# A change to a kernel

A Trainium2 kernel in raw Bass. Each change is traced through the code before it is run; then its result is given, and at the end why.

## The inputs

From the reference program:

~~~python
D_MODEL = 1024
BATCH = 1
SEQ = 512
DEPTH = 2
DEC_BATCH = 8
DEC_SEQ = 8
PAST_LEN = 256
PAGE_SIZE = 128
D_ATTN = D_MODEL // 2
ATTN_HEAD_DIM = 64
N_ATTN_HEADS = D_ATTN // ATTN_HEAD_DIM
ATTN_SCALE = ATTN_HEAD_DIM ** -0.5
D_REC = D_MODEL - D_ATTN
REC_EXPAND = 128
N_REC_HEADS = D_REC // REC_EXPAND
REC_DV = D_REC // N_REC_HEADS
REC_CHUNK = 64
D_FF = 4 * D_MODEL
DILATED_PATTERNS = ((128, 1), (512, 4), (2048, 16))
MAX_WINDOW = max(w for w, _ in DILATED_PATTERNS)
BAND_BLOCK = 128
NUM_BUCKETS = 32
MAX_DISTANCE = MAX_WINDOW
RMS_EPS = 1e-6
NEG_INF = -1e30
MIN_FORGET = 1e-30
IN_COLS = 4 * D_REC + 3 * D_ATTN
kernel_name = "hymba_hgrn2_dilated_swa_decoder_step"
_drawn_inputs = setup_inputs
def setup_inputs(seed: int = 0) -> dict:
    key = jax.random.key(seed)
    ks = jax.random.split(key, 18)
    f32 = jnp.float32
    nrm = lambda k, shape, scale: scale * jax.random.normal(k, shape, f32)
    win = min(MAX_WINDOW, PAST_LEN)
    return {
        "x_prompt": nrm(ks[0], (BATCH, SEQ, D_MODEL), 1.0),
        "x_sample": nrm(ks[1], (DEC_BATCH, DEC_SEQ, D_MODEL), 1.0),
        "state_hgrn": nrm(ks[2], (DEPTH, DEC_BATCH, N_REC_HEADS, REC_EXPAND, REC_DV), 0.5),
        "cache_k": nrm(ks[3], (DEPTH, DEC_BATCH, win, N_ATTN_HEADS, ATTN_HEAD_DIM), 1.0),
        "cache_v": nrm(ks[4], (DEPTH, DEC_BATCH, win, N_ATTN_HEADS, ATTN_HEAD_DIM), 1.0),
        "rel_bias": nrm(ks[5], (NUM_BUCKETS, N_ATTN_HEADS), 0.5),
        "lb_raw": nrm(ks[6], (DEPTH, D_REC), 0.5),
        "w_in": nrm(ks[7], (DEPTH, D_MODEL, IN_COLS), D_MODEL ** -0.5),
        "w_out": nrm(ks[8], (DEPTH, D_MODEL, D_MODEL), D_MODEL ** -0.5),
        "w_up": nrm(ks[9], (DEPTH, D_MODEL, D_FF), D_MODEL ** -0.5),
        "w_down": nrm(ks[10], (DEPTH, D_FF, D_MODEL), D_FF ** -0.5),
        "g_mix_pre": 1.0 + nrm(ks[11], (DEPTH, D_MODEL), 0.02),
        "g_mix_post": 1.0 + nrm(ks[12], (DEPTH, D_MODEL), 0.02),
        "g_mlp_pre": 1.0 + nrm(ks[13], (DEPTH, D_MODEL), 0.02),
        "g_mlp_post": 1.0 + nrm(ks[14], (DEPTH, D_MODEL), 0.02),
        "g_rec_out": 1.0 + nrm(ks[15], (DEPTH, D_REC), 0.02),
        "g_attn_out": 1.0 + nrm(ks[16], (DEPTH, D_ATTN), 0.02),
    }
def setup_inputs(seed=0):
    import zlib
    import numpy as np
    out = dict(_drawn_inputs(seed))
    spreads = {}
    factors = {'g_mix_post': 3.021,
     'g_mlp_pre': 3.179,
     'g_mlp_post': 9.603,
     'g_rec_out': 18.788,
     'g_attn_out': 10.838}
    for name, (base, spread) in spreads.items():
        noise = np.random.default_rng([zlib.crc32(name.encode()), seed]).standard_normal(out[name].shape)
        drawn = base * np.exp(spread * noise) if base else spread * noise
        out[name] = __import__('jax').numpy.asarray(drawn.astype(out[name].dtype))
    for name, factor in factors.items():
        out[name] = (out[name] * factor).astype(out[name].dtype)
    return out
~~~

## The kernel

This version passes the check below. Parts that the changes do not touch are left out, as marked.

~~~python
from contextlib import ExitStack, contextmanager
import numpy as np
import concourse.bass as bass
from concourse import mybir
F32 = mybir.dt.float32
F32R = mybir.dt.float32r
U8 = mybir.dt.uint8
ALU = mybir.AluOpType
ACT = mybir.ActivationFunctionType
AX = mybir.AxisListType
P = 128
DEPTH, D, FF = 2, 1024, 4096
TP, NB, TB = 512, 8, 8
TS = NB * TB
TT = TP + TS
HT = TT // 2
KC = D // P
HR, HA, DH = 4, 8, 64
HP = HA // 2
PAST = 256
CH = TP // P
NEG = -1.0e30
EPS = 1.0e-6
MIN_FORGET = 1.0e-30
WINDOWS = ((128, 1), (512, 4), (2048, 16))
NBUCKET, MAXDIST = 32, 2048
GC = 256
G_IN, G_OUT = 14, 4
NQ = 4
G_UP = G_DOWN = FF // NQ // GC
G_ALL = G_IN + G_OUT + NQ * (G_UP + G_DOWN)
BLK_OUT = 2 * G_IN
BLK_MLP = BLK_OUT + 2 * G_OUT
BLK_Q = 2 * (G_UP + G_DOWN)
B_I, B_F, B_Q, B_V, B_K, B_QA, B_G = 0, 4, 8, 12, 16, 20, 24
LEVELS = 8
S_LEVELS = 4
NREL = 640
N_PAR = 4 * KC + HR + HP
def rel_buckets(dist):
    exact = NBUCKET // 2
    d = np.maximum(dist, exact).astype(np.float32)
    large = exact + (np.log(d / exact) / np.float32(np.log(MAXDIST / exact)) * (NBUCKET - exact)).astype(np.int32)
    return np.where(dist < exact, dist, np.minimum(large, NBUCKET - 1))
def constants():
    eye = np.eye(P, dtype=np.float32)
    half = np.kron(np.eye(2), np.ones((DH, DH))).astype(np.float32)
# ... lines 48 to 65 left out
    def __init__(self, eng, sem):
        self.eng, self.sem, self.n = eng, sem, 0
    def __call__(self, ins):
        ins.then_inc(self.sem, 1)
        self.n = self.n + 1
    def wait(self):
        self.eng.wait_ge(self.sem, self.n)
    @contextmanager
    def loop(self, a, b, per):
        start = self.n
        with self.eng.Fori(a, b) as i:
            self.n = start + (i - a) * per
            yield i
        self.n = start + (b - a) * per
def build(nc, xT, w, par, lbr, relb, s0, kcT, vc, cst_d, msk_d, rel_d, yT, sp_o, kT_o, v_o, ss_o, rel_scr):
    ctx = ExitStack()
    at = [16512]
    def place(name, shape, dt=F32, offset=None):
        size = int(np.prod(shape[1:])) * (1 if dt == U8 else 4)
        if offset is None:
            offset = at[0]
            at[0] += (size + 31) // 32 * 32
        return nc.alloc_sbuf_tensor_at(name, list(shape), dt, offset=offset)
    FB = TT * 4
    x = place("x", [P, KC, TT])
    o_hh = at[0]
    hh = place("h_high", [P, KC, TT], F32R)
    o_hl = at[0]
    hl = place("h_rest", [P, KC, TT], F32R)
# ... lines 95 to 98 left out
    t2, t3 = place("t2", [P, TT]), place("t3", [P, TT])
    cst = place("cst", [P, 288])
    ones = place("ones", [P, P])
    masks = place("masks", [P, LEVELS, P], U8)
    ts_cache = place("ts_cache", [P, PAST])
    ts_new = place("ts_new", [P, HP, TS])
    qbig = place("qbig", [P, HP, NB * 64])
    prm = place("prm", [P, N_PAR])
    lb = place("lb", [P, DEPTH, HR])
    lbc = place("lbc", [P, 2, HR])
    eps = place("eps", [P, 1])
    mx = place("mx", [P, 2, 16])
    f_small = [place(f"f_tot{8 << i}", [P, HR, (TT if i == 0 else TP) // (8 << i)]) for i in range(5)]
    o_proj = at[0]
    proj = place("proj", [P, 28, TT])
    o_v = at[0]
    vt = place("v_tok", [P, CH + 1, 512])
    o_kb = at[0]
    kb = place("k_dec", [P, HR, TT])
    assert at[0] <= 229344, at[0]
    ident = cst[:, 0:P]
    half_ones = cst[:, P:2 * P]
    head_mask = cst[:, 256:264]
    tok_sel = cst[:, 264:280]
# ... lines 123 to 145 left out
    ps_s = place("probs_s", [P, PAST + TS], offset=o_reg[0])
    pts = place("probs_st", [P, 3 * P], offset=o_reg[2])
    mo = place("mo", [P, 512], offset=o_reg[3])
    acc = proj[:, 0:KC, :]
    uh = place("u_high", [P, KC, TT], F32R, offset=o_proj + 8 * FB)
    ul = place("u_rest", [P, KC, TT], F32R, offset=o_proj + 16 * FB)
    sqs = proj[:, 8:16, :]
    ssq, root, inv = proj[:, 16, :], proj[:, 17, :], proj[:, 18, :]
    ys = proj[:, 20:28, :]
    rel_sb = place("rel_sb", [P, HA, NREL], offset=o_proj)
    rel_r = place("rel_r", [P, NREL], offset=o_proj + 4 * HA * NREL)
    rel_l = place("rel_l", [P, HA], offset=o_proj + 4 * (HA + 1) * NREL)
    rel_w = place("rel_w", [P, HA, P], offset=o_proj + 4 * (HA + 1) * NREL + 32)
    masks_f = place("masks_f", [P, LEVELS, P], offset=o_proj + 4 * (HA + 1) * NREL + 32 + 4 * HA * P)
    ps = ctx.enter_context(nc.psum_tensor("ps", [P, 8, 512], F32))
    def sem(name):
        return ctx.enter_context(nc.semaphore(name))
    c_in, c_rel, c_tab, c_bias = sem("c_in"), sem("c_rel"), sem("c_tab"), sem("c_bias")
    c_mm, c_cp, c_set, c_lb, c_exp = sem("c_mm"), sem("c_cp"), sem("c_set"), sem("c_lb"), sem("c_exp")
    c_wide = sem("c_wide")
    with nc.Block() as block:
        @block.sync
        def _(sp):
            for dst, src in ((x[:], xT), (cst[:], cst_d), (masks_f[:], msk_d), (lb[:], lbr),
                             (rel_l[0:NBUCKET, :], relb), (rel_r[0:NBUCKET + 1, :], rel_d)):
                sp.dma_start(dst, src).then_inc(c_in, 16)
            sp.wait_ge(c_cp, 2 * HA)
            sp.dma_start(rel_scr.ap(), rel_sb[:]).then_inc(c_tab, 16)
            sp.wait_ge(c_tab, 16)
            sp.wait_ge(c_set, 1)
            for b in range(2):
                for h in range(HA):
                    r0 = 64 * b + TB * h
                    sp.dma_start(ts_cache[r0:r0 + TB, :],
                                 bass.AP(rel_scr, h * NREL + 255, [[HA * NREL - 1, TB], [1, PAST]])).then_inc(c_bias, 16)
                    for pair in range(HP):
                        c0 = TB * (2 * pair + b)
                        sp.dma_start(ts_new[r0:r0 + TB, pair, c0:c0 + TB],
                                     bass.AP(rel_scr, h * NREL + 511, [[HA * NREL - 1, TB], [1, TB]])).then_inc(c_bias, 16)
            sp.wait_ge(c_bias, 16 * 2 * HA * (1 + HP))
        @block.gpsimd
        def _(pool):
            for n, (tile, value) in enumerate(((ts_new[:], NEG), (qbig[:], 0.0), (ones[:], 1.0), (eps[:], EPS),
                                               (rel_l[NBUCKET:NBUCKET + 1, :], 1.0))):
                if n:
                    pool.wait_ge(c_set, n)
                nc.gpsimd.memset(tile, value).then_inc(c_set, 1)
        @block.tensor
        def _(pe):
            pe.wait_ge(c_in, 96)
            pe.wait_ge(c_wide, 1)
            for h in range(HA):
                for n, cols in enumerate((slice(0, 512), slice(512, NREL))):
                    if h >= 4:
                        pe.wait_ge(c_cp, 2 * (h - 4) + n + 1)
                    nc.tensor.matmul(ps[:, 2 * (h % 4) + n, 0:cols.stop - cols.start], rel_w[0:NBUCKET + 1, h, :],
                                     rel_r[0:NBUCKET + 1, cols], start=True, stop=True).then_inc(c_mm, 1)
        @block.scalar
        def _(act):
            act.wait_ge(c_lb, 2)
            nc.scalar.activation(lb[:], lb[:], ACT.Exp).then_inc(c_exp, 1)
        @block.vector
        def _(dve):
            own = Steps(dve, c_lb)
            dve.wait_ge(c_in, 96)
            dve.wait_ge(c_set, 5)
            nc.vector.tensor_copy(rel_w[0:NBUCKET + 1], rel_l[0:NBUCKET + 1, :].unsqueeze(2)
                                  .broadcast_to([NBUCKET + 1, HA, P])).then_inc(c_wide, 1)
            own(nc.vector.tensor_tensor(lbc[:, 0, :], lb[:, 0, :], lb[:, 1, :], ALU.max))
            own.wait()
            own(nc.vector.tensor_tensor(lb[:], lb[:], lbc[:, 0:1, :].broadcast_to([P, DEPTH, HR]), ALU.subtract))
            dve.wait_ge(c_exp, 1)
            own(nc.vector.tensor_tensor(lbc[:, 0, :], lb[:, 0, :], lb[:, 1, :], ALU.add))
            own.wait()
            own(nc.vector.reciprocal(lbc[:, 1, :], lbc[:, 0, :]))
            own.wait()
            own(nc.vector.tensor_tensor(lb[:], lb[:], lbc[:, 1:2, :].broadcast_to([P, DEPTH, HR]), ALU.mult))
            own.wait()
            own(nc.vector.tensor_tensor(lbc[:, 0, :], lb[:, 0, :], lb[:, 1, :], ALU.add))
            own.wait()
            own(nc.vector.tensor_tensor(lb[:, 1, :], lbc[:, 0, :], lb[:, 0, :], ALU.subtract))
            own.wait()
            own(nc.vector.memset(lb[:, 0, :], 0.0))
            own(nc.vector.tensor_copy(masks[:], masks_f[:]))
            for h in range(HA):
                for n, cols in enumerate((slice(0, 512), slice(512, NREL))):
                    dve.wait_ge(c_mm, 2 * h + n + 1)
                    nc.vector.tensor_copy(rel_sb[:, h, cols], ps[:, 2 * (h % 4) + n, 0:cols.stop - cols.start])\
                        .then_inc(c_cp, 1)
            own.wait()
            dve.wait_ge(c_cp, 2 * HA)
    lay = ["w_in0", "w_in1", "w_hi", "w_ready", "blk", "free", "prm_in",
           "sq", "ssq", "ms", "root", "inv", "scaled", "h_hi", "h_lo", "xr", "dv",
           "z_clamped", "e_f", "e_q", "e_g", "q_gated", "k_gated",
           "v_t", "v_there", "lv", "sc_set", "scs_set", "q_up", "k_up",
           "k_t", "k_there", "u_done", "st_done", "o_done", "o_there", "os_set",
# ... lines 242 to 245 left out
           "kc_in0", "kc_in1", "vc_in0", "vc_in1", "ss_done", "ss_max", "sp_exp", "sp_norm", "sp_t", "spt_there",
           "spv_done", "mo_set", "sel_done",
           "a_sq", "a_ms", "a_root", "a_scaled", "a_hi", "a_lo", "u_set",
           "st_out", "k_out", "v_out0", "v_out1"]
    S = {n: sem(n) for n in lay}
    nums = [S[n].num for n in lay]
    assert nums == list(range(nums[0], nums[0] + len(nums)))
    def pair_of(m, part=slice(0, P)):
        return ps[part, 2 * m:2 * m + 2, 0:HT]
    def halves(ap):
        return ap.rearrange("p (a t) -> p a t", a=2)
    with nc.Fori(0, DEPTH) as l:
        with nc.Block() as block:
            @block.sync
            def _(sp):
                def load(g, s):
                    sp.dma_start(raw[s][:].rearrange("p a b -> p (a b)"),
                                 w[bass.ds(l * G_ALL + g, 1)].rearrange("o p n -> p (o n)")).then_inc(S[f"w_in{s}"], 16)
                load(0, 0)
                load(1, 1)
                with sp.Fori(1, G_ALL // 2) as i:
                    for s in range(2):
                        sp.wait_ge(S["w_ready"], 2 * i + s - 1)
                        load(2 * i + s, s)
            @block.gpsimd
            def _(pool):
                def rest(a, b):
                    with pool.Fori(a, b) as i:
                        for s in range(2):
                            pool.wait_ge(S["w_hi"], 2 * i + s + 1)
                            nc.gpsimd.tensor_tensor(wlo[s][:], raw[s][:], whi[s][:].bitcast(F32),
                                                    ALU.subtract).then_inc(S["w_ready"], 1)
                rest(0, G_IN // 2 + 1)
                tot = [proj[:, B_F:B_F + HR, :], f2[:], f4[:]] + [f[:] for f in f_small]
                for lv in range(1, LEVELS):
                    h = 1 << (lv - 1)
                    wd = TT if h <= 4 else TP
                    for a in range(HR):
                        pool.wait_ge(S["lv"], 4 * lv + a + 1)
                        if lv > 1:
                            pool.wait_ge(S["k_up"], 2 * (4 * (lv - 2) + a + 1))
                        f = tot[lv - 1][:, a, 0:wd // h].rearrange("p (n two) -> p n two", two=2)
                        keys = kb[:, a, 0:wd].rearrange("p (n two h) -> p n two h", two=2, h=h)
                        n = wd // (2 * h)
                        nc.gpsimd.tensor_tensor(keys[:, :, 0, :], keys[:, :, 0, :],
                                                f[:, :, 1].unsqueeze(2).broadcast_to([P, n, h]),
                                                ALU.mult).then_inc(S["k_up"], 1)
                        nc.gpsimd.tensor_tensor(tot[lv][:, a, 0:n], f[:, :, 0], f[:, :, 1], ALU.mult).then_inc(S["k_up"], 1)
                pool.wait_ge(S["o_done"], HR)
                for a in range(HR):
                    if a >= 2:
                        pool.wait_ge(S["su_done"], a - 1)
                    nc.gpsimd.tensor_tensor(v_exp[a % 2][0:TS],
                                            vt[0:TS, CH, a * P:a * P + P].unsqueeze(1).broadcast_to([TS, NB, P]),
                                            seq_mask[0:TS].unsqueeze(2).broadcast_to([TS, NB, P]),
                                            ALU.mult).then_inc(S["v_wide"], 1)
                rest(G_IN // 2 + 1, G_ALL // 2)
            @block.scalar
            def _(act):
                def high(g, s, first=False):
                    act.wait_ge(S[f"w_in{s}"], 8 * (g - s) + 16)
                    if not first:
                        act.wait_ge(S["blk"], 2 * g - 2)
                    nc.scalar.activation(whi[s][:], raw[s][:], ACT.Copy).then_inc(S["w_hi"], 1)
                def norm_stats(k, src):
                    for c in range(KC):
                        if k == 2:
                            act.wait_ge(S["xr"], c + 1)
                        nc.scalar.activation(sqs[:, c, :], src[:, c, :], ACT.Square).then_inc(S["sq"], 1)
                    act.wait_ge(S["ms"], k + 1)
                    nc.scalar.activation(halves(root), ps[:, 4:6, 0:HT], ACT.Sqrt, bias=eps[:],
                                         scale=1.0 / D).then_inc(S["root"], 1)
                def h_high(k):
                    for c in range(KC):
                        act.wait_ge(S["scaled"], KC * k + c + 1)
                        nc.scalar.activation(hh[:, c, :], ys[:, c, :], ACT.Copy).then_inc(S["h_hi"], 1)
                act.dma_start(prm[:], par[bass.ds(l, 1)].rearrange("o p n -> p (o n)")).then_inc(S["prm_in"], 16)
                high(0, 0, True)
                high(1, 1, True)
                norm_stats(0, x)
                h_high(0)
                for seg in range(G_IN // 2):
                    high(2 * seg + 2, 0)
                    high(2 * seg + 3, 1)
                    if seg == 1:
                        act.wait_ge(S["z_clamped"], 1)
                        nc.scalar.activation(kb[:], proj[:, B_F:B_F + HR, :], ACT.Exp, scale=-1.0).then_inc(S["e_f"], 1)
                    if seg == 2:
                        act.wait_ge(S["free"], 2 + B_Q + HR)
# ... lines 335 to 339 left out
                def load_state(a):
                    act.dma_start(s_in[a % 2][:], s0[bass.ds(l * HR + a, 1)].rearrange("o p b v -> p (o b) v"))\
                        .then_inc(S[f"s0_in{a % 2}"], 16)
# ... lines 343 to 345 left out
                for t in range(CH + 1):
                    rows = P if t < CH else TS
                    act.wait_ge(S["v_t"], t + 1)
                    nc.scalar.activation(vt[0:rows, t, :], ps[0:rows, 4 + t % 4, :], ACT.Copy).then_inc(S["v_there"], 1)
                act.wait_ge(S["v_t"], CH + 1)
                act.dma_start(bias[0][:], bass.AP(rel_scr, 127, [[HA * NREL - 1, P], [NREL, HP], [1, TP]])).then_inc(S["b_in0"], 16)
                act.wait_ge(S["k_up"], 2 * HR * (LEVELS - 1))
                act.wait_ge(S["q_up"], HR * LEVELS)
                for a in range(HR):
                    act.wait_ge(S["k_t"], a + 1)
# ... lines 356 to 396 left out
                def load_kv(b):
                    s = b % 2
                    act.dma_start(kc[s][:], kcT[bass.ds(l * NB + b, 1)].rearrange("o p j n -> p (o j) n")).then_inc(S[f"kc_in{s}"], 16)
                    act.dma_start(vcs[s][:], vc[bass.ds(l * NB + b, 1)].rearrange("o p j n -> p (o j) n")).then_inc(S[f"vc_in{s}"], 16)
# ... lines 401 to 441 left out
                for a in range(HP):
                    if a:
                        act.wait_ge(S["a_lo"], a)
                    nc.scalar.activation(t1[:], ao[:, a, :], ACT.Square).then_inc(S["a_sq"], 1)
                    act.wait_ge(S["a_ms"], a + 1)
                    nc.scalar.activation(halves(t2[:]), ps[:, 6:8, 0:HT], ACT.Sqrt, bias=eps[:],
                                         scale=1.0 / DH).then_inc(S["a_root"], 1)
                    act.wait_ge(S["a_scaled"], a + 1)
                    nc.scalar.activation(hh[:, HR + a, :], t3[:], ACT.Copy).then_inc(S["a_hi"], 1)
                with act.Fori(G_IN // 2 + 1, (G_IN + G_OUT) // 2 + 1) as i:
                    for s in range(2):
                        high(2 * i + s, s)
                act.wait_ge(S["free"], 2 + BLK_MLP)
                act.wait_ge(S["k_out"], 16)
                norm_stats(1, acc)
                norm_stats(2, x)
                h_high(2)
                with act.Fori((G_IN + G_OUT) // 2 + 1, G_ALL // 2) as i:
                    for s in range(2):
                        high(2 * i + s, s)
                act.wait_ge(S["free"], 2 + 2 * G_ALL)
                norm_stats(3, acc)
                for out, n in (("st_out", 16), ("v_out0", 16), ("v_out1", 16), ("s_out0", 32), ("s_out1", 32)):
                    act.wait_ge(S[out], n)
            @block.tensor
            def _(pe):
                def gemm(first_group, groups, src_hi, src_lo, src_ready, value):
                    with pe.Fori(0, groups // 2) as i:
                        pe.wait_ge(S[src_ready], value)
                        for s in range(2):
                            pe.wait_ge(S["w_ready"], 2 * i + (first_group + s + 1))
                            for m in range(2):
                                cols = slice(m * P, m * P + P)
                                pe.wait_ge(S["free"], 4 * i + (2 * first_group + 2 * s + m + 1))
                                for c in range(KC):
                                    for n, (wt, act_) in enumerate(((wlo, src_hi), (whi, src_lo), (whi, src_hi))):
                                        for half in range(2):
                                            last = pe.matmul(ps[:, 2 * m + half, 0:HT], wt[s][:, c, cols],
                                                             act_[:, c, half * HT:half * HT + HT],
                                                             start=(c == 0 and n == 0), stop=(c == KC - 1 and n == 2))
                                last.then_inc(S["blk"], 1)
                def norm_sum(k):
                    pe.wait_ge(S["ssq"], (KC - 1) * (k + 1))
                    for half in range(2):
                        last = pe.matmul(ps[:, 4 + half, 0:HT], ones[:], ssq[:, half * HT:half * HT + HT], start=True, stop=True)
                    last.then_inc(S["ms"], 1)
                norm_sum(0)
                gemm(0, G_IN, hh, hl, "h_lo", KC)
                pe.wait_ge(S["free"], 2 + BLK_OUT)
                for t in range(CH + 1):
                    cols = P if t < CH else TS
# ... lines 493 to 635 left out
                    for half in range(2):
                        last = pe.matmul(ps[:, 6 + half, 0:HT], half_ones, t1[:, half * HT:half * HT + HT], start=True, stop=True)
                    last.then_inc(S["a_ms"], 1)
                gemm(G_IN, G_OUT, hh, hl, "a_lo", HP)
                norm_sum(1)
                norm_sum(2)
                with pe.Fori(0, NQ) as q:
                    g0 = q * (G_UP + G_DOWN) + (G_IN + G_OUT)
                    gemm(g0, G_UP, hh, hl, "h_lo", 2 * KC)
                    gemm(g0 + G_UP, G_DOWN, uh, ul, "u_set", q + 1)
                norm_sum(3)
            @block.vector
            def _(dve):
                own = Steps(dve, S["dv"])
                V = nc.vector
                def norm_apply(k, gains, post):
                    for c in range(1, KC):
                        dve.wait_ge(S["sq"], KC * k + c + 1)
                        if c > 1:
                            dve.wait_ge(S["ssq"], (KC - 1) * k + c - 1)
                        V.tensor_tensor(ssq, sqs[:, 0, :] if c == 1 else ssq, sqs[:, c, :], ALU.add).then_inc(S["ssq"], 1)
                    dve.wait_ge(S["root"], k + 1)
                    V.reciprocal(inv, root).then_inc(S["inv"], 1)
                    dve.wait_ge(S["inv"], k + 1)
                    src = acc if post else x
                    for c in range(KC + 1):
                        if c < KC:
                            V.scalar_tensor_tensor(ys[:, c, :], src[:, c, :], gains[:, c:c + 1], inv,
                                                   ALU.mult, ALU.mult).then_inc(S["scaled"], 1)
                        if c and post:
                            dve.wait_ge(S["scaled"], KC * k + c)
                            V.tensor_tensor(x[:, c - 1, :], x[:, c - 1, :], ys[:, c - 1, :], ALU.add).then_inc(S["xr"], 1)
                        elif c:
                            n = KC * (k // 2) + c
                            dve.wait_ge(S["h_hi"], n)
                            V.tensor_tensor(hl[:, c - 1, :], ys[:, c - 1, :], hh[:, c - 1, :].bitcast(F32),
                                            ALU.subtract).then_inc(S["h_lo"], 1)
                def sigmoid_parts(e):
                    own(V.tensor_scalar(e, e, 1.0, None, ALU.add))
                    own.wait()
                    own(V.reciprocal(e, e))
                    own.wait()
                V.memset(mx[:], 0.0).then_inc(S["free"], 2)
                own(V.tensor_copy(lbc[:, 0:1, :], lb[:, bass.ds(l, 1), :]))
                own.wait()
                own(V.tensor_scalar(lbc[:, 1, :], lbc[:, 0, :], -1.0, 1.0, ALU.mult, ALU.add))
                dve.wait_ge(S["prm_in"], 16)
                norm_apply(0, prm[:, 0:KC], False)
                zf, qq, gg = (proj[:, b0:b0 + HR, :] for b0 in (B_F, B_Q, B_G))
                for seg in range(G_IN // 2):
                    for k in range(4):
                        b = 4 * seg + k
                        dve.wait_ge(S["blk"], b + 1)
                        V.tensor_copy(halves(proj[:, b, :]), pair_of(k % 2)).then_inc(S["free"], 1)
                    if seg == 1:
                        dve.wait_ge(S["free"], 2 + 4 * (seg + 1))
# ... lines 692 to 782 left out
                    V.tensor_tensor(hl[:, a, :], t3[:], hh[:, a, :].bitcast(F32), ALU.subtract).then_inc(S["r_lo"], 1)
# ... lines 784 to 812 left out
                                            ALU.mult).then_inc(S["p_norm"], 1)
                dve.wait_ge(S["p_t"], 3 * HA)
                dve.wait_ge(S["pv_done"], HA)
                for p2 in range(HP):
                    m = mx[:, 0, :]
                    dve.wait_ge(S["ss_done"], p2 + 1)
                    V.tensor_tensor(ps_s[:, 0:PAST], ps[:, 0, 0:PAST], ts_cache[:], ALU.add).then_inc(S["ss_max"], 1)
                    V.tensor_tensor(ps_s[:, PAST:PAST + TS], ps[:, 0, PAST:PAST + TS], ts_new[:, p2, :],
                                    ALU.add).then_inc(S["ss_max"], 1)
                    dve.wait_ge(S["ss_max"], 4 * p2 + 2)
                    V.reduce_max(m[:, 0:1], ps_s[:], AX.X).then_inc(S["ss_max"], 1)
                    dve.wait_ge(S["ss_max"], 4 * p2 + 3)
                    V.tensor_scalar(m[:, 1:2], m[:, 0:1], -0.125, None, ALU.mult).then_inc(S["ss_max"], 1)
                    dve.wait_ge(S["sp_exp"], p2 + 1)
# ... lines 827 to 834 left out
                for a in range(HP):
# ... lines 836 to 840 left out
                    dve.wait_ge(S["a_hi"], a + 1)
                    dve.wait_ge(S["a_scaled"], a + 1)
                    V.tensor_tensor(hl[:, HR + a, :], t3[:], hh[:, HR + a, :].bitcast(F32), ALU.subtract).then_inc(S["a_lo"], 1)
                def leave(i, k, add, blocks):
                    dve.wait_ge(S["blk"], 4 * i + (k + 1) + blocks)
                    dst = acc[:, bass.ds(4 * i + k, 1), :].rearrange("p o (a t) -> p (o a) t", a=2)
                    if add:
                        V.tensor_tensor(dst, dst, pair_of(k % 2), ALU.add).then_inc(S["free"], 1)
                    else:
                        V.tensor_copy(dst, pair_of(k % 2)).then_inc(S["free"], 1)
                with dve.Fori(0, G_OUT // 2) as i:
                    for k in range(4):
                        leave(i, k, False, BLK_OUT)
                dve.wait_ge(S["free"], 2 + BLK_MLP)
                norm_apply(1, prm[:, KC:2 * KC], True)
                norm_apply(2, prm[:, 2 * KC:3 * KC], False)
                def up(q):
                    with own.loop(0, G_UP // 2, 3 * 4) as i:
                        for k in range(4):
                            b = q * BLK_Q + BLK_MLP
                            dve.wait_ge(S["blk"], 4 * i + (k + 1) + b)
                            V.tensor_scalar(halves(t1[:]), pair_of(k % 2), 0.0, None, ALU.max).then_inc(S["free"], 1)
                            dve.wait_ge(S["free"], 4 * i + (k + 3) + b)
                            own(V.tensor_tensor(t2[:], t1[:], t1[:], ALU.mult))
                            own.wait()
                            u = uh[:, bass.ds(4 * i + k, 1), :].rearrange("p o t -> p (o t)")
                            own(V.tensor_copy(u, t2[:]))
                            own.wait()
                            u2 = ul[:, bass.ds(4 * i + k, 1), :].rearrange("p o t -> p (o t)")
                            own(V.tensor_tensor(u2, t2[:], u.bitcast(F32), ALU.subtract))
                            own.wait()
                    V.memset(mx[:, 0, 0:1], 0.0).then_inc(S["u_set"], 1)
                def down(q, add):
                    with dve.Fori(0, G_DOWN // 2) as i:
                        for k in range(4):
                            leave(i, k, add, q * BLK_Q + (BLK_MLP + 2 * G_UP))
                dve.wait_ge(S["free"], 2 + BLK_MLP)
                up(0)
                down(0, False)
                n0 = own.n
                per = 3 * 8
                with dve.Fori(1, NQ) as q:
                    own.n = n0 + (q - 1) * per
                    up(q)
                    down(q, True)
                own.n = n0 + (NQ - 1) * per
                norm_apply(3, prm[:, 3 * KC:4 * KC], True)
        nc.sync.sem_clear(range(nums[0], nums[-1] + 1))
        nc.all_engine_barrier()
# ... lines 890 to 892 left out
        def _(sp):
            sp.dma_start(yT, x[:]).then_inc(y_out, 16)
            sp.wait_ge(y_out, 16)
    ctx.close()
def kernel(x_prompt, x_sample, state_hgrn, cache_k, cache_v, rel_bias, lb_raw, w_in, w_out, w_up, w_down,
# ... lines 898 to 901 left out
    L = DEPTH
    x = np.concatenate([f(x_prompt).reshape(TP, D), f(x_sample).reshape(TS, D)], 0)
    blocks = lambda m, n: m.reshape(n, P, -1).transpose(1, 0, 2)
    def groups(m):
        return m.reshape(KC, P, -1, GC).transpose(2, 1, 0, 3).reshape(-1, P, KC * GC)
# ... lines 907 to 932 left out
    i_aps = [nc.dram_tensor(k, v.shape, mybir.dt.from_np(v.dtype), kind="ExternalInput").ap() for k, v in ins.items()]
    o_aps = [nc.dram_tensor(k, s, F32, kind="ExternalOutput").ap() for k, s in outs.items()]
    scratch = nc.dram_tensor("rel_scratch", (P, HA, NREL), F32)
# ... lines 936 to 946 left out
~~~

## The check

Each version is built for the chip and then run in the instruction-level simulator with its race detector on. The run must end, and the outputs must be finite and agree with the reference within bounds. A version can fail by a data race, a semaphore race, a deadlock, NaN or inf, wrong values, a read of memory that it has not written, or a refusal by the build. The simulator fills memory that was never written with NaN and refuses most reads of bytes that still belong to an earlier tile.

## Change 1, to the kernel above

~~~diff
--- before.py
+++ after.py
@@ -116,6 +116,7 @@
     o_kb = at[0]
     kb = place("k_dec", [P, HR, TT])
     assert at[0] <= 229344, at[0]
+    print("SBUF end", at[0])
     ident = cst[:, 0:P]
     half_ones = cst[:, P:2 * P]
     head_mask = cst[:, 256:264]
@@ -149,18 +150,18 @@
     acc = proj[:, 0:KC, :]
     uh = place("u_high", [P, KC, TT], F32R, offset=o_proj + 8 * FB)
     ul = place("u_rest", [P, KC, TT], F32R, offset=o_proj + 16 * FB)
-    sqs = proj[:, 8:16, :]
-    ssq, root, inv = proj[:, 16, :], proj[:, 17, :], proj[:, 18, :]
-    ys = proj[:, 20:28, :]
-    rel_sb = place("rel_sb", [P, HA, NREL], offset=o_proj)
-    rel_r = place("rel_r", [P, NREL], offset=o_proj + 4 * HA * NREL)
-    rel_l = place("rel_l", [P, HA], offset=o_proj + 4 * (HA + 1) * NREL)
-    rel_w = place("rel_w", [P, HA, P], offset=o_proj + 4 * (HA + 1) * NREL + 32)
-    masks_f = place("masks_f", [P, LEVELS, P], offset=o_proj + 4 * (HA + 1) * NREL + 32 + 4 * HA * P)
+    ys = proj[:, 8:16, :]
+    ssq, root, inv = proj[:, 24, :], proj[:, 25, :], proj[:, 26, :]
+    sqs = place("squares", [P, KC, TT], offset=o_v)
+    rel_sb = place("rel_sb", [P, HA, NREL], offset=o_proj + 16 * FB)
+    rel_r = place("rel_r", [P, NREL], offset=o_proj)
+    rel_l = place("rel_l", [P, HA], offset=o_proj + 2 * FB)
+    rel_w = place("rel_w", [P, HA, P], offset=o_proj + 4 * FB)
+    masks_f = place("masks_f", [P, LEVELS, P], offset=o_proj + 6 * FB)
     ps = ctx.enter_context(nc.psum_tensor("ps", [P, 8, 512], F32))
     def sem(name):
         return ctx.enter_context(nc.semaphore(name))
-    c_in, c_rel, c_tab, c_bias = sem("c_in"), sem("c_rel"), sem("c_tab"), sem("c_bias")
+    c_in, c_tab = sem("c_in"), sem("c_tab")
     c_mm, c_cp, c_set, c_lb, c_exp = sem("c_mm"), sem("c_cp"), sem("c_set"), sem("c_lb"), sem("c_exp")
     c_wide = sem("c_wide")
     with nc.Block() as block:
@@ -171,18 +172,6 @@
                 sp.dma_start(dst, src).then_inc(c_in, 16)
             sp.wait_ge(c_cp, 2 * HA)
             sp.dma_start(rel_scr.ap(), rel_sb[:]).then_inc(c_tab, 16)
-            sp.wait_ge(c_tab, 16)
-            sp.wait_ge(c_set, 1)
-            for b in range(2):
-                for h in range(HA):
-                    r0 = 64 * b + TB * h
-                    sp.dma_start(ts_cache[r0:r0 + TB, :],
-                                 bass.AP(rel_scr, h * NREL + 255, [[HA * NREL - 1, TB], [1, PAST]])).then_inc(c_bias, 16)
-                    for pair in range(HP):
-                        c0 = TB * (2 * pair + b)
-                        sp.dma_start(ts_new[r0:r0 + TB, pair, c0:c0 + TB],
-                                     bass.AP(rel_scr, h * NREL + 511, [[HA * NREL - 1, TB], [1, TB]])).then_inc(c_bias, 16)
-            sp.wait_ge(c_bias, 16 * 2 * HA * (1 + HP))
         @block.gpsimd
         def _(pool):
             for n, (tile, value) in enumerate(((ts_new[:], NEG), (qbig[:], 0.0), (ones[:], 1.0), (eps[:], EPS),
@@ -235,7 +224,7 @@
             own.wait()
             dve.wait_ge(c_cp, 2 * HA)
     lay = ["w_in0", "w_in1", "w_hi", "w_ready", "blk", "free", "prm_in",
-           "sq", "ssq", "ms", "root", "inv", "scaled", "h_hi", "h_lo", "xr", "dv",
+           "sq", "ssq", "ms", "root", "inv", "scaled", "h_hi", "h_even", "h_odd", "xr", "xr_odd", "dv",
            "z_clamped", "e_f", "e_q", "e_g", "q_gated", "k_gated",
            "v_t", "v_there", "lv", "sc_set", "scs_set", "q_up", "k_up",
            "k_t", "k_there", "u_done", "st_done", "o_done", "o_there", "os_set",
@@ -246,7 +235,7 @@
            "kc_in0", "kc_in1", "vc_in0", "vc_in1", "ss_done", "ss_max", "sp_exp", "sp_norm", "sp_t", "spt_there",
            "spv_done", "mo_set", "sel_done",
            "a_sq", "a_ms", "a_root", "a_scaled", "a_hi", "a_lo", "u_set",
-           "st_out", "k_out", "v_out0", "v_out1"]
+           "ts_in", "st_out", "k_out", "v_out0", "v_out1"]
     S = {n: sem(n) for n in lay}
     nums = [S[n].num for n in lay]
     assert nums == list(range(nums[0], nums[0] + len(nums)))
@@ -275,7 +264,18 @@
                             pool.wait_ge(S["w_hi"], 2 * i + s + 1)
                             nc.gpsimd.tensor_tensor(wlo[s][:], raw[s][:], whi[s][:].bitcast(F32),
                                                     ALU.subtract).then_inc(S["w_ready"], 1)
-                rest(0, G_IN // 2 + 1)
+                def update_odd(k):
+                    for c in range(1, KC, 2):
+                        pool.wait_ge(S["scaled"], KC * k + c + 1)
+                        nc.gpsimd.tensor_tensor(x[:, c, :], x[:, c, :], ys[:, c, :], ALU.add).then_inc(S["xr_odd"], 1)
+                def rest_odd(k):
+                    for c in range(1, KC, 2):
+                        pool.wait_ge(S["h_hi"], KC * (k // 2) + c + 1)
+                        nc.gpsimd.tensor_tensor(hl[:, c, :], ys[:, c, :], hh[:, c, :].bitcast(F32),
+                                                ALU.subtract).then_inc(S["h_odd"], 1)
+                rest(0, 1)
+                rest_odd(0)
+                rest(1, G_IN // 2 + 1)
                 tot = [proj[:, B_F:B_F + HR, :], f2[:], f4[:]] + [f[:] for f in f_small]
                 for lv in range(1, LEVELS):
                     h = 1 << (lv - 1)
@@ -299,7 +299,11 @@
                                             vt[0:TS, CH, a * P:a * P + P].unsqueeze(1).broadcast_to([TS, NB, P]),
                                             seq_mask[0:TS].unsqueeze(2).broadcast_to([TS, NB, P]),
                                             ALU.mult).then_inc(S["v_wide"], 1)
-                rest(G_IN // 2 + 1, G_ALL // 2)
+                rest(G_IN // 2 + 1, (G_IN + G_OUT) // 2 + 1)
+                update_odd(1)
+                rest_odd(2)
+                rest((G_IN + G_OUT) // 2 + 1, G_ALL // 2)
+                update_odd(3)
             @block.scalar
             def _(act):
                 def high(g, s, first=False):
@@ -307,11 +311,9 @@
                     if not first:
                         act.wait_ge(S["blk"], 2 * g - 2)
                     nc.scalar.activation(whi[s][:], raw[s][:], ACT.Copy).then_inc(S["w_hi"], 1)
-                def norm_stats(k, src):
-                    for c in range(KC):
-                        if k == 2:
-                            act.wait_ge(S["xr"], c + 1)
-                        nc.scalar.activation(sqs[:, c, :], src[:, c, :], ACT.Square).then_inc(S["sq"], 1)
+                def square(k, src, c):
+                    nc.scalar.activation(sqs[:, c, :], src[:, c, :], ACT.Square).then_inc(S["sq"], 1)
+                def norm_root(k):
                     act.wait_ge(S["ms"], k + 1)
                     nc.scalar.activation(halves(root), ps[:, 4:6, 0:HT], ACT.Sqrt, bias=eps[:],
                                          scale=1.0 / D).then_inc(S["root"], 1)
@@ -322,7 +324,9 @@
                 act.dma_start(prm[:], par[bass.ds(l, 1)].rearrange("o p n -> p (o n)")).then_inc(S["prm_in"], 16)
                 high(0, 0, True)
                 high(1, 1, True)
-                norm_stats(0, x)
+                for c in range(KC):
+                    square(0, x, c)
+                norm_root(0)
                 h_high(0)
                 for seg in range(G_IN // 2):
                     high(2 * seg + 2, 0)
@@ -348,6 +352,17 @@
                     act.wait_ge(S["v_t"], t + 1)
                     nc.scalar.activation(vt[0:rows, t, :], ps[0:rows, 4 + t % 4, :], ACT.Copy).then_inc(S["v_there"], 1)
                 act.wait_ge(S["v_t"], CH + 1)
+                act.wait_ge(c_tab, 16)
+                for b in range(2):
+                    rows = slice(64 * b, 64 * b + 64)
+                    act.dma_start(ts_cache[rows, :].rearrange("(h t) r -> h t r", h=HA),
+                                  bass.AP(rel_scr, 255, [[NREL, HA], [HA * NREL - 1, TB], [1, PAST]]))\
+                        .then_inc(S["ts_in"], 16)
+                    for pair in range(HP):
+                        c0 = TB * (2 * pair + b)
+                        act.dma_start(ts_new[rows, pair, c0:c0 + TB].rearrange("(h t) u -> h t u", h=HA),
+                                      bass.AP(rel_scr, 511, [[NREL, HA], [HA * NREL - 1, TB], [1, TB]]))\
+                            .then_inc(S["ts_in"], 16)
                 act.dma_start(bias[0][:], bass.AP(rel_scr, 127, [[HA * NREL - 1, P], [NREL, HP], [1, TP]])).then_inc(S["b_in0"], 16)
                 act.wait_ge(S["k_up"], 2 * HR * (LEVELS - 1))
                 act.wait_ge(S["q_up"], HR * LEVELS)
@@ -448,32 +463,45 @@
                                          scale=1.0 / DH).then_inc(S["a_root"], 1)
                     act.wait_ge(S["a_scaled"], a + 1)
                     nc.scalar.activation(hh[:, HR + a, :], t3[:], ACT.Copy).then_inc(S["a_hi"], 1)
-                with act.Fori(G_IN // 2 + 1, (G_IN + G_OUT) // 2 + 1) as i:
+                act.wait_ge(S["k_out"], 16)
+                act.wait_ge(S["v_out0"], 16)
+                act.wait_ge(S["v_out1"], 16)
+                for g in range(G_OUT):
+                    high(G_IN + 2 + g, g % 2)
+                    for c in range(2 * g, 2 * g + 2):
+                        act.wait_ge(S["free"], 2 + BLK_OUT + c + 1)
+                        square(1, acc, c)
+                norm_root(1)
+                for c in range(KC):
+                    act.wait_ge(S["xr_odd" if c % 2 else "xr"], c // 2 + 1)
+                    square(2, x, c)
+                norm_root(2)
+                h_high(2)
+                with act.Fori((G_IN + G_OUT) // 2 + 1, G_ALL // 2 - 1) as i:
                     for s in range(2):
                         high(2 * i + s, s)
-                act.wait_ge(S["free"], 2 + BLK_MLP)
-                act.wait_ge(S["k_out"], 16)
-                norm_stats(1, acc)
-                norm_stats(2, x)
-                h_high(2)
-                with act.Fori((G_IN + G_OUT) // 2 + 1, G_ALL // 2) as i:
-                    for s in range(2):
-                        high(2 * i + s, s)
-                act.wait_ge(S["free"], 2 + 2 * G_ALL)
-                norm_stats(3, acc)
+                high(G_ALL - 2, 0)
+                for c in range(KC):
+                    if c == 2:
+                        high(G_ALL - 1, 1)
+                    act.wait_ge(S["free"], 2 + 2 * (G_ALL - G_DOWN) + c + 1)
+                    square(3, acc, c)
+                norm_root(3)
                 for out, n in (("st_out", 16), ("v_out0", 16), ("v_out1", 16), ("s_out0", 32), ("s_out1", 32)):
                     act.wait_ge(S[out], n)
             @block.tensor
             def _(pe):
-                def gemm(first_group, groups, src_hi, src_lo, src_ready, value):
+                def gemm(first_group, groups, src_hi, src_lo, ready):
                     with pe.Fori(0, groups // 2) as i:
-                        pe.wait_ge(S[src_ready], value)
                         for s in range(2):
                             pe.wait_ge(S["w_ready"], 2 * i + (first_group + s + 1))
                             for m in range(2):
                                 cols = slice(m * P, m * P + P)
                                 pe.wait_ge(S["free"], 4 * i + (2 * first_group + 2 * s + m + 1))
                                 for c in range(KC):
+                                    if s == 0 and m == 0:
+                                        name, value = ready(c)
+                                        pe.wait_ge(S[name], value)
                                     for n, (wt, act_) in enumerate(((wlo, src_hi), (whi, src_lo), (whi, src_hi))):
                                         for half in range(2):
                                             last = pe.matmul(ps[:, 2 * m + half, 0:HT], wt[s][:, c, cols],
@@ -481,12 +509,20 @@
                                                              start=(c == 0 and n == 0), stop=(c == KC - 1 and n == 2))
                                 last.then_inc(S["blk"], 1)
                 def norm_sum(k):
-                    pe.wait_ge(S["ssq"], (KC - 1) * (k + 1))
-                    for half in range(2):
-                        last = pe.matmul(ps[:, 4 + half, 0:HT], ones[:], ssq[:, half * HT:half * HT + HT], start=True, stop=True)
+                    blocks = [sqs[:, c, :] for c in range(KC)] if k % 2 == 0 else [ssq, sqs[:, KC - 1, :]]
+                    for n, blk in enumerate(blocks):
+                        if k % 2 and n == 0:
+                            pe.wait_ge(S["ssq"], (KC - 2) * (k // 2 + 1))
+                        else:
+                            pe.wait_ge(S["sq"], KC * k + (KC if k % 2 else n + 1))
+                        for half in range(2):
+                            last = pe.matmul(ps[:, 4 + half, 0:HT], ones[:], blk[:, half * HT:half * HT + HT],
+                                             start=(n == 0), stop=(n == len(blocks) - 1))
                     last.then_inc(S["ms"], 1)
+                def normed(k):
+                    return lambda c: ("h_odd" if c % 2 else "h_even", KC // 2 * (k // 2) + c // 2 + 1)
                 norm_sum(0)
-                gemm(0, G_IN, hh, hl, "h_lo", KC)
+                gemm(0, G_IN, hh, hl, normed(0))
                 pe.wait_ge(S["free"], 2 + BLK_OUT)
                 for t in range(CH + 1):
                     cols = P if t < CH else TS
@@ -636,40 +672,45 @@
                     for half in range(2):
                         last = pe.matmul(ps[:, 6 + half, 0:HT], half_ones, t1[:, half * HT:half * HT + HT], start=True, stop=True)
                     last.then_inc(S["a_ms"], 1)
-                gemm(G_IN, G_OUT, hh, hl, "a_lo", HP)
+                gemm(G_IN, G_OUT, hh, hl, lambda c: ("r_lo", c + 1) if c < HR else ("a_lo", c - HR + 1))
                 norm_sum(1)
                 norm_sum(2)
                 with pe.Fori(0, NQ) as q:
                     g0 = q * (G_UP + G_DOWN) + (G_IN + G_OUT)
-                    gemm(g0, G_UP, hh, hl, "h_lo", 2 * KC)
-                    gemm(g0 + G_UP, G_DOWN, uh, ul, "u_set", q + 1)
+                    gemm(g0, G_UP, hh, hl, normed(2))
+                    gemm(g0 + G_UP, G_DOWN, uh, ul, lambda c: ("u_set", q * KC + (c + 1)))
                 norm_sum(3)
             @block.vector
             def _(dve):
                 own = Steps(dve, S["dv"])
                 V = nc.vector
+                def sum_squares(k, c):
+                    if c < 2:
+                        return
+                    n = (KC - 2) * (k // 2)
+                    dve.wait_ge(S["sq"], KC * k + c)
+                    if c > 2:
+                        dve.wait_ge(S["ssq"], n + c - 2)
+                    V.tensor_tensor(ssq, sqs[:, 0, :] if c == 2 else ssq, sqs[:, c - 1, :], ALU.add).then_inc(S["ssq"], 1)
                 def norm_apply(k, gains, post):
-                    for c in range(1, KC):
-                        dve.wait_ge(S["sq"], KC * k + c + 1)
-                        if c > 1:
-                            dve.wait_ge(S["ssq"], (KC - 1) * k + c - 1)
-                        V.tensor_tensor(ssq, sqs[:, 0, :] if c == 1 else ssq, sqs[:, c, :], ALU.add).then_inc(S["ssq"], 1)
                     dve.wait_ge(S["root"], k + 1)
                     V.reciprocal(inv, root).then_inc(S["inv"], 1)
                     dve.wait_ge(S["inv"], k + 1)
                     src = acc if post else x
-                    for c in range(KC + 1):
+                    for c in range(KC + 2):
                         if c < KC:
                             V.scalar_tensor_tensor(ys[:, c, :], src[:, c, :], gains[:, c:c + 1], inv,
                                                    ALU.mult, ALU.mult).then_inc(S["scaled"], 1)
-                        if c and post:
-                            dve.wait_ge(S["scaled"], KC * k + c)
-                            V.tensor_tensor(x[:, c - 1, :], x[:, c - 1, :], ys[:, c - 1, :], ALU.add).then_inc(S["xr"], 1)
-                        elif c:
-                            n = KC * (k // 2) + c
-                            dve.wait_ge(S["h_hi"], n)
-                            V.tensor_tensor(hl[:, c - 1, :], ys[:, c - 1, :], hh[:, c - 1, :].bitcast(F32),
-                                            ALU.subtract).then_inc(S["h_lo"], 1)
+                        b = c - 1 if post else c - 2
+                        if b < 0 or b % 2 or b >= KC:
+                            continue
+                        if post:
+                            dve.wait_ge(S["scaled"], KC * k + b + 1)
+                            V.tensor_tensor(x[:, b, :], x[:, b, :], ys[:, b, :], ALU.add).then_inc(S["xr"], 1)
+                        else:
+                            dve.wait_ge(S["h_hi"], KC * (k // 2) + b + 1)
+                            V.tensor_tensor(hl[:, b, :], ys[:, b, :], hh[:, b, :].bitcast(F32),
+                                            ALU.subtract).then_inc(S["h_even"], 1)
                 def sigmoid_parts(e):
                     own(V.tensor_scalar(e, e, 1.0, None, ALU.add))
                     own.wait()
@@ -681,6 +722,7 @@
                 own(V.tensor_scalar(lbc[:, 1, :], lbc[:, 0, :], -1.0, 1.0, ALU.mult, ALU.add))
                 dve.wait_ge(S["prm_in"], 16)
                 norm_apply(0, prm[:, 0:KC], False)
+                dve.wait_ge(c_tab, 16)
                 zf, qq, gg = (proj[:, b0:b0 + HR, :] for b0 in (B_F, B_Q, B_G))
                 for seg in range(G_IN // 2):
                     for k in range(4):
@@ -813,6 +855,7 @@
                                             ALU.mult).then_inc(S["p_norm"], 1)
                 dve.wait_ge(S["p_t"], 3 * HA)
                 dve.wait_ge(S["pv_done"], HA)
+                dve.wait_ge(S["ts_in"], 16 * 2 * (1 + HP))
                 for p2 in range(HP):
                     m = mx[:, 0, :]
                     dve.wait_ge(S["ss_done"], p2 + 1)
@@ -841,21 +884,21 @@
                     dve.wait_ge(S["a_hi"], a + 1)
                     dve.wait_ge(S["a_scaled"], a + 1)
                     V.tensor_tensor(hl[:, HR + a, :], t3[:], hh[:, HR + a, :].bitcast(F32), ALU.subtract).then_inc(S["a_lo"], 1)
-                def leave(i, k, add, blocks):
-                    dve.wait_ge(S["blk"], 4 * i + (k + 1) + blocks)
+                def leave(b, add):
+                    i, k, before = b
+                    dve.wait_ge(S["blk"], 4 * i + (k + 1 + before))
                     dst = acc[:, bass.ds(4 * i + k, 1), :].rearrange("p o (a t) -> p (o a) t", a=2)
                     if add:
                         V.tensor_tensor(dst, dst, pair_of(k % 2), ALU.add).then_inc(S["free"], 1)
                     else:
                         V.tensor_copy(dst, pair_of(k % 2)).then_inc(S["free"], 1)
-                with dve.Fori(0, G_OUT // 2) as i:
-                    for k in range(4):
-                        leave(i, k, False, BLK_OUT)
-                dve.wait_ge(S["free"], 2 + BLK_MLP)
+                for c in range(KC):
+                    leave((c // 4, c % 4, BLK_OUT), False)
+                    sum_squares(1, c)
                 norm_apply(1, prm[:, KC:2 * KC], True)
                 norm_apply(2, prm[:, 2 * KC:3 * KC], False)
                 def up(q):
-                    with own.loop(0, G_UP // 2, 3 * 4) as i:
+                    with own.loop(0, G_UP // 2, 2 * 4) as i:
                         for k in range(4):
                             b = q * BLK_Q + BLK_MLP
                             dve.wait_ge(S["blk"], 4 * i + (k + 1) + b)
@@ -867,23 +910,25 @@
                             own(V.tensor_copy(u, t2[:]))
                             own.wait()
                             u2 = ul[:, bass.ds(4 * i + k, 1), :].rearrange("p o t -> p (o t)")
-                            own(V.tensor_tensor(u2, t2[:], u.bitcast(F32), ALU.subtract))
-                            own.wait()
-                    V.memset(mx[:, 0, 0:1], 0.0).then_inc(S["u_set"], 1)
+                            V.tensor_tensor(u2, t2[:], u.bitcast(F32), ALU.subtract).then_inc(S["u_set"], 1)
+                            dve.wait_ge(S["u_set"], 4 * i + (k + 1) + q * KC)
                 def down(q, add):
                     with dve.Fori(0, G_DOWN // 2) as i:
                         for k in range(4):
-                            leave(i, k, add, q * BLK_Q + (BLK_MLP + 2 * G_UP))
-                dve.wait_ge(S["free"], 2 + BLK_MLP)
+                            leave((i, k, q * BLK_Q + (BLK_MLP + 2 * G_UP)), add)
                 up(0)
                 down(0, False)
                 n0 = own.n
-                per = 3 * 8
-                with dve.Fori(1, NQ) as q:
+                per = 2 * 8
+                with dve.Fori(1, NQ - 1) as q:
                     own.n = n0 + (q - 1) * per
                     up(q)
                     down(q, True)
-                own.n = n0 + (NQ - 1) * per
+                own.n = n0 + (NQ - 2) * per
+                up(NQ - 1)
+                for c in range(KC):
+                    leave((c // 4, c % 4, 2 * (G_ALL - G_DOWN)), True)
+                    sum_squares(3, c)
                 norm_apply(3, prm[:, 3 * KC:4 * KC], True)
         nc.sync.sem_clear(range(nums[0], nums[-1] + 1))
         nc.all_engine_barrier()
~~~

### Trace

1. Hunks in order.
- A `print` is added.
- The norm scratch moves. `ys` goes to proj 8..15, `ssq`/`root`/`inv` to proj 24..26, and `sqs` to `o_v`, over `vt` and `kb`. The setup tables move inside `o_proj`.
- The setup bias DMAs and `c_rel`, `c_bias` go.
- `h_lo` is replaced by `h_even`/`h_odd`, and `xr_odd` and `ts_in` are added.
- Pool takes the odd chunks through `update_odd` and `rest_odd`.
- Act interleaves `square` with `high` and issues ten bias DMAs per layer.
- PE gets per-chunk waits in `gemm` and sums the squares in banks 4 and 5.
- DVE gets `sum_squares`, new loops in `norm_apply`, per-block `u_set`, and a peeled last q.

2. Setup overlap, with FB = 2304.
- `rel_r` covers 0..2560, `rel_l` starts at 4608, and `rel_w` covers 9216..13312.
- `masks_f` covers 13824..17920, and `rel_sb` covers 36864..57344.
- `sqs` takes 18432 bytes at `o_v`. `vt` (10240) plus `kb` (9216) is 19456, so it fits.
- Does layer 0's first norm overwrite `rel_sb` while its DMA to `rel_scr` still reads it? `ys` ends at 36864 exactly, and `root` starts at 57600.
- `ssq` (55296..57600) does overlap, but `sum_squares` is called only with k = 1 and 3.
- The proj copies come after `dve.wait_ge(c_tab, 16)`. Closed. `c_tab` is outside the cleared range and has one increment of 16.

3. Norm 0.
- PE adds eight chunks with `start=(n == 0)`, the halves in separate banks, waiting `sq` 1..8.
- Act reads after `ms` 1. `kb` is rewritten by act in seg 1, after that same wait.
- Pool runs `rest(0, 1)` (w_hi 1, 2) and then `rest_odd(0)` (h_hi 2, 4, 6, 8). Act issues `h_high(0)` before `high(2, 0)`, so no cycle forms.
- DVE writes even hl chunks at c = 2, 4, 6, 8 (b = 0, 2, 4, 6), four increments. `normed(0)` wants 1..4 on each semaphore.
- Proj 8..15 is overwritten only after `blk`, and the first block waits for every `h_odd` and `h_even`. All readers of `ys` are therefore finished.

4. Output projection and norm 1.
- Does act stall PE? At g = 0, `high(16, 0)` waits blk 30, which is group 14. Squares 0 and 1 wait free 31 and 32, blocks 28 and 29.
- g = 1 waits blk 32, g = 2 blk 34 and g = 3 blk 36. Block 35 needs blocks up to 33 evicted.
- DVE at c = 7 waits sq 15, that is chunk 6, squared after `high(19, 1)`. That needs blk 36, reachable because DVE had already evicted block 33 at c = 5. No cycle.
- `ssq` gets six increments covering chunks 0..6, and PE adds `sqs[:, KC - 1, :]`. The waits are 6 and sq 16. The sum is complete.
- The removed `free` wait before `norm_apply(1)` is covered: act's last square waits free 38 and `root` 2 follows it.

5. `sqs` overwrites `vt` and `kb` here. The `v_out0`, `v_out1` and `k_out` DMAs are waited at 16 just before. Engine readers come before the attention output that act has already waited for through `a_scaled`. Which aliases use `o_v` or `o_kb` in the left-out placements is not visible.

6. Norms 1 to 2.
- Pool's odd x chunks wait `scaled` 10..16, and act's squares of x wait `xr` or `xr_odd` 1..4.
- `norm_apply(2)` rewrites `ys` after root 3, which follows all eight updates. It therefore also follows pool's reads of `ys`.
- Banks 4 and 5 are reused after `sq` 17, which act issues after its root 2 read has fed `xr`.
- `uh` aliases `ys`. DVE writes `uh` after an MLP `blk`, whose gemm waited for all of `h_odd` and `h_even` at the count 8.

7. MLP counts.
- `up` does two `own` steps per block, so 16 per q, matching `per = 2 * 8`. After q = 1 and 2, `own.n` is n0 + 32, matching `(NQ - 2) * per`.
- `u_set` rises by 8 per q. PE waits q·8 + c + 1, and DVE waits the same before reusing `t2`.
- Could `up(q+1)` overwrite `uh` under PE? `down(q)` waits for all its blocks first. Closed.

8. Last down and norm 3.
- Act covers groups 20..47 in the loop, then 48, then 49 at c = 2.
- Squares 0 and 1 wait free 95 and 96, blocks 92 and 93. `high(49)` waits blk 96, and block 95 needs evictions only through 93.
- DVE's sum at c = 2 needs squares 0 and 1, which precede `high(49)`. At c = 3 it needs square 2, after blk 96. No cycle.
- `ssq` reaches 12 and `sq` 32, as PE waits.
- `update_odd(3)` waits `scaled` 26..32. The output DMA follows the barrier.

9. Bias DMAs, the new operand form: `ts_cache[rows, :].rearrange("(h t) r -> h t r", h=HA)`.
- Each layer has ten DMAs, 160 counts. DVE waits `16 * 2 * (1 + HP)` = 160 before reading.
- Row 64b + 8h + t reads offset 255 + h·640 + t·(5120 − 1), the same element as the removed per-head loop. The 511 form agrees.
- The `NEG` fill precedes it across the setup block.
- Is the SBUF side legal? The Trainium skill's DMA page warns that a non-leading dim stepping whole partitions builds but mis-addresses, its example being `(k p) f -> p k f`.
- Here t steps one partition in dim 1. Unlike the example, h and t stay in order: [8 rows, 8][1 row, 8] is one uniform run of 64 partitions and can fold into dim 0.
- Whether the builder folds it is not shown by the printed lines. Unfolded, the t = 1..7 rows would land in `ts_new` and `qbig`, and most `ts_cache` rows would stay unwritten.

10. Operand checks.
- Pool writes `hl` (F32R) in SBUF, as it does `wlo`, and touches no PSUM.
- `r_lo` gates chunks 0..3 and `a_lo` chunks 4..7 of the output gemm, matching the writers of `hl[:, a, :]` and `hl[:, HR + a, :]`.

11. Every count, alias and wait that is printed closes. The riskiest new access is the split-partition bias DMA. Its addresses are right as an in-order split and `dve.wait_ge(S["ts_in"], ...)` closes its timing, but the addressing warning remains a real doubt. A pass is the likelier forecast.

Verdict before the run: it passes the check (chance of passing: 62 in 100).

### Result

The version was refused by the build.

~~~text
AssertionError: Cannot rearrange SBTensorHandle or PSumTensorHandle across different partitions
  line 981, in kernel: build(nc, *i_aps, *o_aps, scratch)
  line 307, in build: @block.scalar
  line 358, in _: act.dma_start(ts_cache[rows, :].rearrange("(h t) r -> h t r", h=HA),
~~~

## Trying a fix

Step 9 doubted this operand. The builder refuses at line 358 to split the partition axis of `ts_cache[rows, :]`; the `ts_new` rearrange would meet the same refusal. The repair must give each head eight plain rows and raise the `ts_in` count from 160 to 1280.

~~~diff
--- before.py
+++ after.py
@@ -355,13 +355,14 @@
                 act.wait_ge(c_tab, 16)
                 for b in range(2):
-                    rows = slice(64 * b, 64 * b + 64)
-                    act.dma_start(ts_cache[rows, :].rearrange("(h t) r -> h t r", h=HA),
-                                  bass.AP(rel_scr, 255, [[NREL, HA], [HA * NREL - 1, TB], [1, PAST]]))\
-                        .then_inc(S["ts_in"], 16)
-                    for pair in range(HP):
-                        c0 = TB * (2 * pair + b)
-                        act.dma_start(ts_new[rows, pair, c0:c0 + TB].rearrange("(h t) u -> h t u", h=HA),
-                                      bass.AP(rel_scr, 511, [[NREL, HA], [HA * NREL - 1, TB], [1, TB]]))\
+                    for h in range(HA):
+                        r0 = 64 * b + TB * h
+                        act.dma_start(ts_cache[r0:r0 + TB, :],
+                                      bass.AP(rel_scr, h * NREL + 255, [[HA * NREL - 1, TB], [1, PAST]]))\
                             .then_inc(S["ts_in"], 16)
+                        for pair in range(HP):
+                            c0 = TB * (2 * pair + b)
+                            act.dma_start(ts_new[r0:r0 + TB, pair, c0:c0 + TB],
+                                          bass.AP(rel_scr, h * NREL + 511, [[HA * NREL - 1, TB], [1, TB]]))\
+                                .then_inc(S["ts_in"], 16)
                 act.dma_start(bias[0][:], bass.AP(rel_scr, 127, [[HA * NREL - 1, P], [NREL, HP], [1, TP]])).then_inc(S["b_in0"], 16)
                 act.wait_ge(S["k_up"], 2 * HR * (LEVELS - 1))
@@ -856,5 +857,5 @@
                 dve.wait_ge(S["p_t"], 3 * HA)
                 dve.wait_ge(S["pv_done"], HA)
-                dve.wait_ge(S["ts_in"], 16 * 2 * (1 + HP))
+                dve.wait_ge(S["ts_in"], 16 * 2 * HA * (1 + HP))
                 for p2 in range(HP):
                     m = mx[:, 0, :]
~~~

Both sides of every bias DMA are now two-dimensional and equal in shape, in the form that the passing kernel used in its setup block. Each layer issues 80 of them, so `ts_in` reaches 1280, which DVE awaits exactly. The remaining risk is a fault that the early refusal hid, above all an unseen reader or alias of `vt` or `kb` under `sqs`. The printed counts close, so a pass is the likelier outcome. Chance of passing: 77 in 100.

The patched version passed the check.

The pass confirms that per-head DMAs on plain row slices, with `ts_in` awaited at 1280, are accepted and give right values; the patched version was not run on a chip. The patch cures the fault for the check. It gives up the merging: 80 bias DMAs per layer instead of ten, still issued by act inside the layer. The `ts_new` operand had the same form and was mended with it; no run tested either operand alone. The text before the run says that the repair must use eight plain rows per head, but the run shows only that this repair works, not that it is the only one.

## Why change 1 failed

The rule comes from the message: a `rearrange` of a raw SBUF or PSUM tensor (an `SBTensorHandle` or `PSumTensorHandle`) may not divide its partition axis. The axis named first in `place("ts_cache", [P, PAST])` is that axis, so the call is refused while the scalar block is traced, whatever addresses the rows would have. Before the change, a Python loop over `h` did the split, each DMA took a plain slice of eight rows, and only the DRAM side was a hand-built pattern.

On a chip. The build refuses this version, so no program exists and nothing reaches a chip.

The trace in hindsight. Step 9 found the place and kept it only as a doubt: the split "is one uniform run of 64 partitions and can fold into dim 0". The rows are one consecutive run, but this builder does not fold the split: it refuses the call. The step left open whether the builder folds the pattern, but weighed only a fold or a mis-addressed write, not a refusal. The printed code pointed towards caution: the setup code that the change removed used one DMA per head on `ts_cache[r0:r0 + TB, :]`, and the printed rearranges of SBUF tensors keep `p` whole, such as `"p (a t) -> p a t"`. The Trainium skill's DMA page also says to do the blocking with separate DMAs or on the DRAM side. The page says that its example mis-addresses rather than failing to build, so the exact refusal is known only from the message.

Step 11 called this the riskiest access and still forecast a pass. Step 9's 160 counts and matching addresses were right but could not decide the case. The patched version kept the rest of the change and passed, so the doubt in step 5 about unseen aliases of `o_v` and `o_kb` led to no failure in the check.

To carry over. When a raw Bass SBUF or PSUM tensor (an `SBTensorHandle` or `PSumTensorHandle`) is rearranged, as when per-head DMAs are merged into one, check whether the pattern splits the partition axis: this builder refuses `"(h t) r -> h t r"` on it, even where the rows are consecutive.
